# A change to a kernel

A Trainium2 kernel in raw Bass. Each change is traced through the code before it is run; then its result is given, and at the end why.

## The inputs

From the reference program:

~~~python
D_MODEL = 1024
BATCH = 1
SEQ = 2048
DEPTH = 1
DEC_BATCH = 8
DEC_SEQ = 8
PAST_LEN = 4096
PAGE_SIZE = 128
HEAD_DIM = 64
H_A = 4
H_B = 6
H_C = 6
D_A = H_A * HEAD_DIM
D_B = H_B * HEAD_DIM
D_C = H_C * HEAD_DIM
D_MIX = D_A + D_B + D_C
D_FF = 4 * D_MODEL
DILATIONS = ((128, 1), (512, 4), (2048, 16))
MAX_WINDOW = 2048
BLK = 128
MLSTM_CHUNK = 128
RMS_EPS = 1e-6
SB_BIAS_INIT = -8.0
PROJ_SIZES = (D_A, D_A, D_A, D_A, H_A, H_A, D_B, D_B, D_B, D_C, D_C, D_C)
PROJ_COLS = sum(PROJ_SIZES)
kernel_name = 'hymba_mlstm_dilated_stickbreaking_step'
_drawn_inputs = setup_inputs
def setup_inputs(seed: int = 0) -> dict:
    key = jax.random.key(seed)
    ks = jax.random.split(key, 24)
    nrm = jax.random.normal
    n_pages = PAST_LEN // PAGE_SIZE
    n_phys = (DEC_BATCH * n_pages * 5) // 4
    wb = min(MAX_WINDOW, PAST_LEN)
    page_table = jax.random.permutation(ks[9], n_phys)[:DEC_BATCH * n_pages]
    page_table = page_table.reshape(DEC_BATCH, n_pages).astype(jnp.int32)
    return {
        'x_prompt': nrm(ks[0], (BATCH, SEQ, D_MODEL), jnp.float32),
        'x_sample': nrm(ks[1], (DEC_BATCH, DEC_SEQ, D_MODEL), jnp.float32),
        'state_mlstm_c': 0.1 * nrm(ks[2], (DEPTH, DEC_BATCH, H_A, HEAD_DIM, HEAD_DIM), jnp.float32),
        'state_mlstm_n': 0.5 * nrm(ks[3], (DEPTH, DEC_BATCH, H_A, HEAD_DIM), jnp.float32),
        'state_mlstm_m': 0.5 * nrm(ks[4], (DEPTH, DEC_BATCH, H_A), jnp.float32),
        'cache_win_k': nrm(ks[5], (DEPTH, DEC_BATCH, wb, H_B, HEAD_DIM), jnp.float32),
        'cache_win_v': nrm(ks[6], (DEPTH, DEC_BATCH, wb, H_B, HEAD_DIM), jnp.float32),
        'cache_sb_k': nrm(ks[7], (DEPTH, n_phys, PAGE_SIZE, H_C, HEAD_DIM), jnp.float32),
        'cache_sb_v': nrm(ks[8], (DEPTH, n_phys, PAGE_SIZE, H_C, HEAD_DIM), jnp.float32),
        'page_table': page_table,
        'w_in': nrm(ks[10], (DEPTH, D_MODEL, PROJ_COLS), jnp.float32) * D_MODEL ** -0.5,
        'b_igate': 0.1 * nrm(ks[11], (DEPTH, H_A), jnp.float32),
        'b_fgate': 3.0 + 0.1 * nrm(ks[12], (DEPTH, H_A), jnp.float32),
        'b_sb': SB_BIAS_INIT + 0.1 * nrm(ks[21], (DEPTH, H_C), jnp.float32),
        'g_mlstm': 1.0 + 0.05 * nrm(ks[13], (DEPTH, D_A), jnp.float32),
        'w_out': nrm(ks[14], (DEPTH, D_MIX, D_MODEL), jnp.float32) * D_MIX ** -0.5,
        'g_pre_mix': 1.0 + 0.05 * nrm(ks[15], (DEPTH, D_MODEL), jnp.float32),
        'g_post_mix': 1.0 + 0.05 * nrm(ks[16], (DEPTH, D_MODEL), jnp.float32),
        'g_pre_mlp': 1.0 + 0.05 * nrm(ks[17], (DEPTH, D_MODEL), jnp.float32),
        'g_post_mlp': 1.0 + 0.05 * nrm(ks[18], (DEPTH, D_MODEL), jnp.float32),
        'w_up': nrm(ks[19], (DEPTH, D_MODEL, D_FF), jnp.float32) * D_MODEL ** -0.5,
        'w_down': nrm(ks[20], (DEPTH, D_FF, D_MODEL), jnp.float32) * D_FF ** -0.5,
    }
def setup_inputs(seed=0):
    import zlib
    import numpy as np
    out = dict(_drawn_inputs(seed))
    spreads = {}
    factors = {'b_sb': 8.0}
    for name, (base, spread) in spreads.items():
        noise = np.random.default_rng([zlib.crc32(name.encode()), seed]).standard_normal(out[name].shape)
        drawn = base * np.exp(spread * noise) if base else spread * noise
        out[name] = __import__('jax').numpy.asarray(drawn.astype(out[name].dtype))
    for name, factor in factors.items():
        out[name] = (out[name] * factor).astype(out[name].dtype)
    return out
~~~

## The kernel

This version passes the check below. Parts that the changes do not touch are left out, as marked.

~~~python
from contextlib import ExitStack
import concourse.bass as bass
from concourse import mybir
F32 = mybir.dt.float32
F32R = mybir.dt.float32r
I32 = mybir.dt.int32
ALU = mybir.AluOpType
ACT = mybir.ActivationFunctionType
AX = mybir.AxisListType
P = 128
D = 1024
KD = D // P
# ... lines 13 to 15 left out
SEQ = 2048
NT = SEQ // P
DB, DT = 8, 8
NS = DB * DT
TP = SEQ + P
FF = 4 * D
KF = FF // P
WIN = 2048
# ... lines 24 to 43 left out
    def sb(self, name, shape, dt=F32):
        return self.ctx.enter_context(self.nc.sbuf_tensor(f"{self.phase}_{name}", shape, dt))
    def ps(self, name, shape):
        return self.ctx.enter_context(self.nc.psum_tensor(f"{self.phase}_{name}", shape, F32))
    def sem(self, name):
        self.sems.append(self.nc.alloc_semaphore(f"{self.phase}_{name}"))
        return self.sems[-1]
# ... lines 51 to 53 left out
def wait_apart(eng, sem, value, passed):
    eng.wait_ge(sem, value)
    eng.sem_inc(passed, 1)
# ... lines 57 to 70 left out
        ident = m.sb("ident", [P, P])
        X = [m.sb(f"X{i}", [P, D]) for i in range(2)]
# ... lines 73 to 79 left out
        eps = m.sb("eps", [P, 1])
# ... lines 81 to 85 left out
        consts = m.sem("consts")
        x_in = [m.sem(f"x_in{i}") for i in range(2)]
        h_in = [m.sem(f"h_in{i}") for i in range(3)]
# ... lines 89 to 91 left out
        wh_ok = m.sem("wh_ok")
        wl_ok = m.sem("wl_ok")
        turned = m.sem("turned")
# ... lines 95 to 140 left out
            def weights(p, k):
                a, e = PASSES[p][0][0], PASSES[p][2][1]
                w = p * KD + k
                if w >= 2:
                    sp.wait_ge(wl_ok, w - 1)
                sp.dma_start(WS[k % 2][:, 0:e - a], A["w_in"][k * P:(k + 1) * P, a:e]).then_inc(ws_in[k % 2], 16)
# ... lines 147 to 245 left out
            def weights(p, k):
                w = p * KD + k
                n = PASSES[p][2][1] - PASSES[p][0][0]
                dve.wait_ge(wh_ok, w + 1)
                dve.scalar_tensor_tensor(out=WL[p % 2][:, k, 0:n], in0=WS[k % 2][:, 0:n], scalar=g_pre[:, k:k + 1],
                                         in1=WH[p % 2][:, k, 0:n].bitcast(F32), op0=ALU.mult, op1=ALU.subtract).then_inc(wl_ok, 1)
# ... lines 252 to 322 left out
    CH = 512
# ... lines 324 to 328 left out
    U = len(units)
# ... lines 330 to 345 left out
        ident = m.sb("ident", [P, P])
# ... lines 347 to 352 left out
        ZP = [m.ps(f"ZP{i}", [P, CH]) for i in range(NB_)]
        YP = [m.ps(f"YP{i}", [P, CH]) for i in range(2)]
        consts = m.sem("consts")
        pads = m.sem("pads")
        passed = m.sem("passed")
# ... lines 358 to 363 left out
        zc_ok = m.sem("zc_ok")
# ... lines 365 to 367 left out
        s_ok = m.sem("s_ok")
# ... lines 369 to 372 left out
        y_out = [m.sem(f"y_out{i}") for i in range(2)]
# ... lines 374 to 427 left out
            def weights(g, u):
                c, k, h, a = units[u]
                act.wait_ge(arg_ok, g * U + u + 1 + NL)
                act.wait_ge(av_ok, g * U + u - NA_ + 1 + AV0)
                act.activation(T[u % NA_][:, a:CH], ZP[u % NB_][:, a:CH], ACT.Exp, bias=bh[:, h:h + 1]).then_inc(a_ok, 1)
            def store(g, c):
                act.wait_ge(yc_ok, g * 4 + c + 3)
                act.dma_start(S["yT"][bass.ds(g + 5, 1), :, c * CH:(c + 1) * CH].rearrange("a p t -> p (a t)"), YS[c % 2][:, :]).then_inc(y_out[c % 2], 16)
# ... lines 436 to 536 left out
def dilated_prompt_phase(nc, A, S, O):
# ... lines 538 to 560 left out
        for trips, first, prev, rows, before in bodies:
# ... lines 562 to 568 left out
    with ExitStack() as ctx:
        m = Mem(nc, ctx, "pb")
        X = [m.sb(f"X{i}", [P, 3, HB // 2, P]) for i in range(4)]
# ... lines 572 to 576 left out
        OT = [m.sb(f"OT{i}", [P, OUTW]) for i in range(2)]
        nm = [m.sb(f"nm{i}", [P, HB]) for i in range(2)]
        mask = m.sb("mask", [P, 256])
        ident = m.sb("ident", [P, P])
        TP_ = m.ps("TP", [P, 2, 512])
        SP = [m.ps(f"SP{i}", [P, 3, 512]) for i in range(2)]
        consts = m.sem("consts")
        zero_ok = m.sem("zero_ok")
        passed, passed_dve, passed_pool = m.sem("passed"), m.sem("passed_dve"), m.sem("passed_pool")
        x_in = [m.sem(f"x_in{i}") for i in range(4)]
# ... lines 587 to 589 left out
        s_ok = m.sem("s_ok")
# ... lines 591 to 735 left out
def dilated_merge_phase(nc, A, S, O):
    W = NB + 2 * HB
    G0 = NA // P
    with ExitStack() as ctx:
        m = Mem(nc, ctx, "pm")
        R = [m.sb(f"R{i}", [P, 3, W]) for i in range(2)]
# ... lines 742 to 746 left out
        Y = [m.sb(f"Y{i}", [P, NB]) for i in range(2)]
        YT = [m.sb(f"YT{i}", [P, 3, P]) for i in range(2)]
        ident = m.sb("ident", [P, P])
        YP = m.ps("YP", [P, 3, P])
        consts = m.sem("consts")
        passed = m.sem("passed")
# ... lines 753 to 758 left out
        y_out = [m.sem(f"y_out{i}") for i in range(2)]
        block = ctx.enter_context(nc.Block())
        STEPS = 11
# ... lines 762 to 835 left out
    R = NS if sample else P
# ... lines 837 to 839 left out
        X = [m.sb(f"X{i}", [P, QB]) for i in range(2)]
        QT = [m.sb(f"QT{i}", [P, 2, R]) for i in range(2)]
        KZ = [m.sb(f"KZ{i}", [P, 2, 2, R]) for i in range(2)]
        bias = m.sb("bias", [P, 2 * HA])
        gm = m.sb("gm", [P, NA])
        eps = m.sb("eps", [P, 1])
        ident, tri, ones, last = (m.sb(x, [P, P]) for x in ("ident", "tri", "ones", "last"))
# ... lines 847 to 889 left out
        x_in = [m.sem(f"x_in{i}") for i in range(2)]
        passed, passed_dve = m.sem("passed"), m.sem("passed_dve")
        y_out = m.sem("y_out")
# ... lines 893 to 967 left out
            def chunk(t, s):
                if not sample:
                    wait_apart(sp, ok["done"], t + 1, passed)
                load(t, s)
# ... lines 972 to 976 left out
            def chunk(t, s):
                x, n = X[s], t + 1
                r = slice(0, R)
                def run(out, in_, func, after, name, **kw):
                    act.wait_ge(ok[after], n)
                    act.activation(out, in_, func, **kw).then_inc(ok[name], 1)
                act.wait_ge(ok["done"], t + 2)
                run(ex[r, :], nf[r, :], ACT.Exp, "nf", "ex")
                run(sp_[r, :], ex[r, :], ACT.Ln, "ex", "sp", bias=1.0)
                run(OG[r, :], x[r, OA:OA + NA], ACT.Exp, "nf", "og", scale=-1.0)
                run(EX[r, :, :], EX[r, :, :], ACT.Exp, "wx", "wex")
                act.wait_ge(ok["ngs"], n)
                for h in range(HA):
                    ins = act.activation(DD[r, h, :], AM[r, h, :], ACT.Exp, bias=ng[r, h:h + 1])
                ins.then_inc(ok["dec"], 1)
                run(EE[r, :, :], EE[r, :, :], ACT.Exp, "ee", "eex")
                run(ST[r, :, :], pA[r, :, 0:R], ACT.Copy, "st", "stc")
                run(rs[r, :], r1[r, :], ACT.Ln, "ssq", "ln", scale=1.0 / HD, bias=eps[r, :])
                run(rs[r, :], rs[r, :], ACT.Exp, "ln", "rsq", scale=-0.5)
                act.wait_ge(ok["done"], t + 3)
                cols = t * P + row0
                for c in range(2 if sample else 1):
                    act.dma_start(S["yT"][0:2, :, bass.ds(cols + c * NS, R)].rearrange("g p t -> p g t"), YT[:, :, :]).then_inc(y_out, 16)
                act.wait_ge(y_out, (t + 1) * 16 + (16 if sample else 0))
                act.sem_inc(ok["drain"], 1)
# ... lines 1002 to 1212 left out
def dilated_sample_phase(nc, A, S, O):
    PAIRS, HT_, TL = 3, 2 * DT, 10
    C = PAIRS * HT_
    with ExitStack() as ctx:
# ... lines 1217 to 1227 left out
        Z = m.sb("Z", [P, TL + 1, C])
# ... lines 1229 to 1234 left out
        ident = m.sb("ident", [P, P])
        ones = m.sb("ones", [P, P])
        KTP = [m.ps(f"KTP{i}", [P, 4, P]) for i in range(4)]
        ZP = m.ps("ZP", [P, TL, C])
        SP = m.ps("SP", [P, 512])
        YP = m.ps("YP", [P, PAIRS, HT_])
# ... lines 1241 to 1243 left out
        passed, passed_pe = m.sem("passed"), m.sem("passed_pe")
        kv_in = [m.sem(f"kv_in{i}") for i in range(2)]
        y_out = m.sem("y_out")
# ... lines 1247 to 1361 left out
            def turn(b, s):
                pe.wait_ge(kv_in[s], (b - s) * 112 + 224)
                for j in range(8):
                    pe.wait_ge(ok["kt_a" if j % 2 == 0 else "kt_v"], b * 4 + j // 2 + 1)
                    for i in range(4 if j < 7 else 2):
                        x = 4 * j + i
                        ins = pe.transpose(KTP[j % 4][:, i, :], K[s][:, x // PAIRS, x % PAIRS * P:(x % PAIRS + 1) * P], ident[:, :])
                    ins.then_inc(ok["kt_ps"], 1)
# ... lines 1370 to 1396 left out
def stick_sample_phase(nc, A, S, O):
    NP, PAIRS, HT_ = 8, 3, 2 * DT
    NG, C = PAGES // NP, PAIRS * HT_
    with ExitStack() as ctx:
# ... lines 1401 to 1414 left out
        SL = [m.sb(f"SL{i}", [P, NP + 1, C]) for i in range(2)]
        AR = m.sb("AR", [P, NP, C])
        T = [m.sb(f"T{i}", [P, NP, C]) for i in range(2)]
        SI = m.sb("SI", [P, DB, C])
# ... lines 1419 to 1421 left out
        ident = m.sb("ident", [P, P])
# ... lines 1423 to 1425 left out
        ZP = m.ps("ZP", [P, NP, C])
        AP_ = m.ps("AP", [P, NP, C])
        YP = [m.ps(f"YP{i}", [P, PAIRS, HT_]) for i in range(2)]
        consts = m.sem("consts")
        t_in = m.sem("t_in")
        passed = m.sem("passed")
# ... lines 1432 to 1443 left out
        zc_ok = m.sem("zc_ok")
# ... lines 1445 to 1447 left out
        s_ok = m.sem("s_ok")
# ... lines 1449 to 1453 left out
        y_out = m.sem("y_out")
# ... lines 1455 to 1467 left out
        def _(pool):
# ... lines 1469 to 1476 left out
            pool.affine_select(out=ntri[:, :], in_=ntri[:, :], compare_op=ALU.is_ge, fill=0.0, base=0,
                               pattern=[[-1, P]], channel_multiplier=1).then_inc(consts, 1)
            pool.wait_ge(consts, 3)
            new = maskn[:, :, :].rearrange("p b (h t) -> p b h t", h=2)
            pool.affine_select(out=new, in_=new, compare_op=ALU.is_ge, fill=NEG, base=0,
                               pattern=[[-DT, DB], [0, 2], [0, DT]], channel_multiplier=1).then_inc(consts, 1)
            pool.wait_ge(consts, 4)
            pool.affine_select(out=new, in_=new, compare_op=ALU.is_gt, fill=NEG, base=0,
                               pattern=[[DT, DB], [0, 2], [1, DT]], channel_multiplier=-1).then_inc(consts, 1)
# ... lines 1486 to 1510 left out
        def _(act):
# ... lines 1512 to 1519 left out
            def weights(n, s):
                act.wait_ge(ar_ok, n + 2)
                act.activation(T[s][:, :, :], AR[:, :, :], ACT.Exp).then_inc(a_ok, 1)
# ... lines 1523 to 1543 left out
        def _(dve):
# ... lines 1545 to 1583 left out
            def output(b, q_next):
                dve.wait_ge(av_ok, (b + 1) * NG + 2)
                for h in range(2):
                    half = slice(h * HD, (h + 1) * HD)
                    src = YP[0][half, :, h * DT:(h + 1) * DT]
# ... lines 1589 to 1594 left out
            def group(b, q, n, nxt):
# ... lines 1596 to 1604 left out
                if q == 0:
                    src = SI[:, bass.ds(b, 1), :].rearrange("p a c -> p (a c)")
                else:
                    src = SL[1 - s][:, NP, :]
# ... lines 1609 to 1664 left out
            def transpose(b, q, n, banks):
                s = q % 2
                for j in banks:
                    if j == 0:
                        pe.wait_ge(k_in[s], (b * (NG // 2) + q // 2) * (16 * NP) + 16 * NP)
                    pe.wait_ge(kt_a if j % 2 == 0 else kt_v, n * 3 + j // 2 + 1)
                    for i in range(4):
                        x = 4 * j + i
                        ins = pe.transpose(KTP[(6 * q + j) % 4][:, i, :], KP[s][:, x // PAIRS, x % PAIRS * P:(x % PAIRS + 1) * P], ident[:, :])
                    ins.then_inc(kt_ps, 1)
# ... lines 1675 to 1697 left out
def mix_out_phase(nc, A, S, O):
    with ExitStack() as ctx:
        m = Mem(nc, ctx, "p3")
        W = m.sb("W", [P, KD, D])
        g_post = m.sb("g_post", [P, D])
        g_mlp = m.sb("g_mlp", [P, KD])
        eps = m.sb("eps", [P, 1])
        ident = m.sb("ident", [P, P])
        Y = [m.sb(f"Y{i}", [P, KD, P]) for i in range(2)]
        X = [m.sb(f"X{i}", [P, D]) for i in range(2)]
# ... lines 1708 to 1710 left out
        H = [m.sb(f"H{i}", [P, KD, P]) for i in range(2)]
        sq = m.sb("sq", [P, D])
        st = [m.sb(f"st{i}", [P, 6]) for i in range(2)]
        Z = [m.ps(f"Z{i}", [P, 2, 512]) for i in range(2)]
        HP = m.ps("HP", [P, 2, 512])
        w_in = m.sem("w_in")
        consts = m.sem("consts")
        passed = m.sem("passed")
        y_in = [m.sem(f"y_in{i}") for i in range(2)]
        z_ok = m.sem("z_ok")
        sq_ok = m.sem("sq_ok")
        root_ok = m.sem("root_ok")
        rec_ok = m.sem("rec_ok")
# ... lines 1724 to 1726 left out
        turned = m.sem("turned")
# ... lines 1728 to 1737 left out
        def _(sp):
# ... lines 1739 to 1742 left out
            def load(t, s):
                cols = bass.ds(t * P, P)
# ... lines 1745 to 1752 left out
            def step(t, s, i, more=True):
                if more:
                    nxt = sp.snap((t + 2) * P) if not isinstance(t, int) else (t + 2) * P
# ... lines 1756 to 1772 left out
        def _(pool):
# ... lines 1774 to 1776 left out
            pool.memset(eps[:, :], EPS).then_inc(consts, 1)
            pool.memset(ident[:, :], 0.0).then_inc(consts, 1)
            pool.wait_ge(consts, 34)
            pool.affine_select(out=ident[:, :], in_=ident[:, :], compare_op=ALU.not_equal, fill=1.0, base=0,
                               pattern=[[-1, P]], channel_multiplier=1).then_inc(consts, 1)
        @block.scalar
        def _(act):
            act.wait_ge(consts, 35)
            def step(t, s, i):
                act.wait_ge(z_ok, t + 1)
                act.activation(sq[:, :], Z[s][:, :, :].rearrange("p a b -> p (a b)"), ACT.Square, accum_out=st[s][:, 0:1]).then_inc(sq_ok, 1)
                act.wait_ge(sq_ok, 2 * t + 1)
                act.activation(st[s][:, 1:2], st[s][:, 0:1], ACT.Sqrt, scale=1.0 / D, bias=eps[:, :]).then_inc(root_ok, 1)
                act.wait_ge(x1_ok, t + 1)
                act.activation(sq[:, :], X1[s][:, :], ACT.Square, accum_out=st[s][:, 3:4]).then_inc(sq_ok, 1)
                act.wait_ge(sq_ok, 2 * t + 2)
                act.activation(st[s][:, 4:5], st[s][:, 3:4], ACT.Sqrt, scale=1.0 / D, bias=eps[:, :]).then_inc(root_ok, 1)
            steps(act, step)
        @block.vector
        def _(dve):
            dve.sem_inc(h_ok, 1)
            dve.wait_ge(consts, 35)
            def step(t, s, i):
                dve.wait_ge(root_ok, 2 * t + 1)
                dve.reciprocal(st[s][:, 2:3], st[s][:, 1:2]).then_inc(rec_ok, 1)
                dve.wait_ge(rec_ok, 2 * t + 1)
                dve.scalar_tensor_tensor(out=V[:, :], in0=Z[s][:, :, :].rearrange("p a b -> p (a b)"), scalar=st[s][:, 2:3],
                                         in1=g_post[:, :], op0=ALU.mult, op1=ALU.mult).then_inc(v_ok, 1)
# ... lines 1805 to 1810 left out
                dve.tensor_tensor(X1[s][:, :], V[:, :], X[s][:, :], ALU.add).then_inc(x1_ok, 1)
                dve.wait_ge(root_ok, 2 * t + 2)
                dve.reciprocal(st[s][:, 5:6], st[s][:, 4:5]).then_inc(rec_ok, 1)
                dve.wait_ge(rec_ok, 2 * t + 2)
                dve.tensor_scalar(XN[s][:, :], X1[s][:, :], st[s][:, 5:6], None, ALU.mult).then_inc(xn_ok, 1)
                dve.wait_ge(turned, t + 1)
# ... lines 1817 to 1823 left out
        def _(pe):
# ... lines 1825 to 1827 left out
            def project(t, s, i):
                pe.wait_ge(y_in[s], 32 * i + 32 + (16 if isinstance(t, int) and t == NT else 0))
                pe.wait_ge(v_ok, t + 1)
                for h in range(2):
                    for k in range(KD):
                        ins = pe.matmul(Z[s][:, h, :], Y[s][:, k, :], W[:, k, h * 512:h * 512 + 512], start=(k == 0), stop=(k == KD - 1))
                ins.then_inc(z_ok, 1)
            def turn(t, s):
                pe.wait_ge(xn_ok, t + 1)
                pe.wait_ge(h_ok, t + 1)
                for k in range(KD):
                    ins = pe.transpose(HP[:, k // 4, (k % 4) * P:(k % 4 + 1) * P], XN[s][:, k * P:(k + 1) * P], ident[:, :])
                ins.then_inc(turned, 1)
            project(0, 0, 0)
            with pe.Fori(0, NT // 2 - 1) as i:
                for s in range(2):
                    project(i * 2 + s + 1, 1 - s, i + s)
                    turn(i * 2 + s, s)
            project(NT - 1, 1, NT // 2 - 1)
            turn(NT - 2, 0)
            project(NT, 0, NT // 2)
# ... lines 1849 to 1877 stand in the diff
        h_in = m.sem("h_in")
        x_in = m.sem("x_in")
        g_in = m.sem("g_in")
        hh_ok = m.sem("hh_ok")
        hl_ok = m.sem("hl_ok")
        wh_ok = m.sem("wh_ok")
# ... lines 1884 to 2093 stand in the diff
        ("xh", (NT + 1, P, D)),
        ("xl", (NT + 1, P, D)),
        ("qkT", (GROUPS, P, TP)),
        ("br", (3, SEQ, NB + 2 * HB)),
        ("yT", (KD, P, TP)),
        ("x1", (TP, D)),
        ("hT", (KD, P, TP)))}
    project_phase(nc, A, S, O)
    stick_prompt_phase(nc, A, S, O)
    dilated_prompt_phase(nc, A, S, O)
    dilated_merge_phase(nc, A, S, O)
    mlstm_chunks(nc, A, S, O, False)
    mlstm_chunks(nc, A, S, O, True)
    dilated_sample_phase(nc, A, S, O)
    stick_sample_phase(nc, A, S, O)
    mix_out_phase(nc, A, S, O)
    mlp_phase(nc, A, S, O)
_INS = [("x_prompt", "x_prompt", (SEQ, D)), ("x_sample", "x_sample", (NS, D)),
        ("state_c", "state_mlstm_c", (DB, HA, HD, HD)), ("state_n", "state_mlstm_n", (DB, HA, HD)),
        ("state_m", "state_mlstm_m", (DB, HA)),
        ("cache_win_k", "cache_win_k", (DB, WIN, NB)), ("cache_win_v", "cache_win_v", (DB, WIN, NB)),
        ("cache_sb_k", "cache_sb_k", (-1, PAGE, NC)), ("cache_sb_v", "cache_sb_v", (-1, PAGE, NC)),
        ("page_table", "page_table", (DB, PAGES)),
        ("w_in", "w_in", (D, COLS)), ("b_igate", "b_igate", (HA,)), ("b_fgate", "b_fgate", (HA,)), ("b_sb", "b_sb", (HC,)),
        ("g_mlstm", "g_mlstm", (NA,)), ("w_out", "w_out", (D, D)),
        ("g_pre_mix", "g_pre_mix", (D,)), ("g_post_mix", "g_post_mix", (D,)),
        ("g_pre_mlp", "g_pre_mlp", (D,)), ("g_post_mlp", "g_post_mlp", (D,)),
# ... lines 2121 to 2133 left out
    arrays, A, O = {}, {}, {}
# ... lines 2135 to 2140 left out
    for name, shape, _ in _OUTS:
        O[name] = nc.dram_tensor(f"out_{name}", shape, F32, kind="ExternalOutput").ap()
# ... lines 2143 to 2145 left out
~~~

## The check

Each version is built for the chip and then run in the instruction-level simulator with its race detector on. The run must end, and the outputs must be finite and agree with the reference within bounds. A version can fail by a data race, a semaphore race, a deadlock, NaN or inf, wrong values, a read of memory that it has not written, or a refusal by the build. The simulator fills memory that was never written with NaN and refuses most reads of bytes that still belong to an earlier tile.

## Change 1, to the kernel above

~~~diff
--- before.py
+++ after.py
@@ -1849,29 +1849,46 @@
             turn(NT - 1, 1)
             turn(NT, 0)
 def mlp_phase(nc, A, S, O):
-    CH, NCH = 512, SEQ // 512
-    assert 2 * NCH == DB
-    RU, RD = 2, 4
+    CH = 424
+    TOKENS = SEQ + NS
+    NCH = -(-TOKENS // CH)
+    N = [min(CH, TOKENS - c * CH) for c in range(NCH)]
+    RU, RD, RS, RT = 2, 4, 3, 3
+    TQ = 4
+    STEPS = 2 * KF
+    NEXT = 40
+    def tiles(c):
+        out, t = [], c * CH
+        while t < min(c * CH + CH, SEQ):
+            rows = min(P, c * CH + N[c] - t, SEQ - t)
+            out.append((t - c * CH, rows, O["y_prompt"][t:t + rows, :]))
+            t += rows
+        if c == NCH - 1:
+            out.append((SEQ - c * CH, NS, O["y_sample"][:, :]))
+        return out
+    assert all(len(tiles(c)) == TQ for c in range(NCH))
     with ExitStack() as ctx:
         m = Mem(nc, ctx, "p4")
         g_post = m.sb("g_post", [P, D])
         eps = m.sb("eps", [P, 1])
+        ident = m.sb("ident", [P, P])
         WU = [m.sb(f"WU{i}", [P, KD, P]) for i in range(RU)]
         WUH = [m.sb(f"WUH{i}", [P, KD, P], F32R) for i in range(RU)]
         WUL = [m.sb(f"WUL{i}", [P, KD, P], F32R) for i in range(RU)]
-        WD = [m.sb(f"WD{i}", [P, CH]) for i in range(RD)]
-        H = m.sb("H", [P, KD, CH])
+        WD = m.sb("WD", [P, RD, 512])
+        WDH = [m.sb(f"WDH{i}", [P, 512], F32R) for i in range(RS)]
+        WDL = [m.sb(f"WDL{i}", [P, 512], F32R) for i in range(RS)]
+        HZ = m.sb("HZ", [P, KD, CH])
         HI = m.sb("HI", [P, KD, CH], F32R)
         LO = m.sb("LO", [P, KD, CH], F32R)
-        U = m.sb("U", [P, KF, CH])
-        Z = [m.sb(f"Z{i}", [P, D]) for i in range(4)]
-        X = [m.sb(f"X{i}", [P, D]) for i in range(4)]
-        sq = m.sb("sq", [P, 512])
-        st = [m.sb(f"st{i}", [P, 5]) for i in range(4)]
-        UP = [m.ps(f"UP{i}", [P, CH]) for i in range(4)]
-        ZP = [m.ps(f"ZP{i}", [P, 512]) for i in range(4)]
+        UH = m.sb("UH", [P, KF, CH], F32R)
+        UL = m.sb("UL", [P, KF, CH], F32R)
+        R = [m.sb(f"R{i}", [P, CH]) for i in range(RT)]
+        X = m.sb("X", [P, D])
+        Y = m.sb("Y", [P, D])
+        st = [m.sb(f"st{i}", [P, 3]) for i in range(2)]
+        PS = [m.ps(f"PS{i}", [P, 2, 512]) for i in range(4)]
         consts = m.sem("consts")
-        passed = m.sem("passed")
         moved = m.sem("moved")
         wu_in = [m.sem(f"wu_in{i}") for i in range(RU)]
         wd_in = [m.sem(f"wd_in{i}") for i in range(RD)]
@@ -1884,210 +1901,312 @@
         wl_ok = m.sem("wl_ok")
         dh_ok = m.sem("dh_ok")
         dl_ok = m.sem("dl_ok")
+        up_ok = m.sem("up_ok")
         r_ok = m.sem("r_ok")
-        up_ok = m.sem("up_ok")
-        u_ok = m.sem("u_ok")
-        dn_step = m.sem("dn_step")
-        zsq_ok = m.sem("zsq_ok")
-        zc_ok = m.sem("zc_ok")
-        sum_ok = m.sem("sum_ok")
+        s_ok = m.sem("s_ok")
+        uh_ok = m.sem("uh_ok")
+        ul_ok = m.sem("ul_ok")
+        dn_ok = m.sem("dn_ok")
+        za_ok = m.sem("za_ok")
+        zv_ok = m.sem("zv_ok")
+        turned = m.sem("turned")
+        sq_ok = m.sem("sq_ok")
         root_ok = m.sem("root_ok")
         rec_ok = m.sem("rec_ok")
         zn_ok = m.sem("zn_ok")
         y_ok = m.sem("y_ok")
         y_out = m.sem("y_out")
-        y_free = m.sem("y_free")
         block = ctx.enter_context(nc.Block())
+        def bank(c, i):
+            return PS[2 * (c % 2) + i // 2][:, i % 2, :]
+        def turned_tile(c, q):
+            return PS[(2 * (c % 2) + q) % 4] if c == NCH - 1 else PS[2 * (c % 2) + q % 2]
+        def x_tile(c, q):
+            if c < NCH - 1 or q == 0:
+                return X[:, :]
+            if q < 3:
+                return WU[q - 1][:, :, :].rearrange("p k n -> p (k n)")
+            return WD[:, 0:2, :].rearrange("p a n -> p (a n)")
         @block.sync
         def _(sp):
-            def up(c, f, slot, used):
-                sp.wait_ge(used, c * KF + f + 1)
-                sp.dma_start(WU[slot][:, :, :], A["w_up"][:, bass.ds(f * P, P)].rearrange("(k p) n -> p k n", p=P)).then_inc(wu_in[slot], 16)
-            def down(c, h, f, slot):
-                sp.wait_ge(dl_ok, (c * 2 + h) * KF + f + 1)
-                sp.dma_start(WD[slot][:, :], A["w_down"][bass.ds(f * P, P), bass.ds(h * 512, 512)]).then_inc(wd_in[slot], 16)
-            def chunk(c, used):
-                with sp.Fori(0, KF // RU) as j:
-                    for q in range(RU):
-                        up(c, j * RU + q, q, used)
-                for h in range(2):
-                    with sp.Fori(0, KF // RD) as j:
-                        for q in range(RD):
-                            down(c, h, j * RD + q, q)
-            with sp.Fori(0, NCH) as c:
-                chunk(c, wl_ok)
-            chunk(NCH, up_ok)
+            def up(c, f):
+                u = c * KF + f
+                if u >= RU:
+                    sp.wait_ge(wl_ok, u + 1 - RU)
+                sp.dma_start(WU[u % RU][:, :, :], A["w_up"][:, f * P:(f + 1) * P].rearrange("(k p) n -> p k n", p=P)).then_inc(wu_in[u % RU], 16)
+            def down(c, j):
+                g, (h, f) = c * STEPS + j, divmod(j, KF)
+                if g >= RD:
+                    sp.wait_ge(dl_ok, g + 1 - RD)
+                sp.dma_start(WD[:, g % RD, :], A["w_down"][f * P:(f + 1) * P, h * 512:h * 512 + 512]).then_inc(wd_in[g % RD], 16)
+            def load_h(c, k, n):
+                sp.dma_start(HZ[:, k:k + n, 0:N[c]], S["hT"][k:k + n, :, c * CH:c * CH + N[c]].rearrange("g p t -> p g t")).then_inc(h_in, 16)
+            def load_x(c, q):
+                off, rows, _ = tiles(c)[q]
+                sp.dma_start(x_tile(c, q)[0:rows, :], S["x1"][c * CH + off:c * CH + off + rows, :]).then_inc(x_in, 16)
+            def store(c, q):
+                _, rows, dst = tiles(c)[q]
+                sp.wait_ge(y_ok, c * TQ + q + 1)
+                sp.dma_start(dst, x_tile(c, q)[0:rows, :]).then_inc(y_out, 16)
+            for k in range(0, KD, 2):
+                load_h(0, k, 2)
+                if k < 2 * RU:
+                    up(0, k // 2)
+            for c in range(NCH):
+                for f in range(KF):
+                    if f >= RU:
+                        up(c, f)
+                    if c and f >= 2 and (f - 2) % 3 == 0:
+                        q = (f - 2) // 3
+                        if 1 <= q <= TQ:
+                            store(c - 1, q - 1)
+                        if q < TQ:
+                            if (c - 1) * TQ + q:
+                                sp.wait_ge(y_out, 16 * ((c - 1) * TQ + q))
+                            load_x(c - 1, q)
+                    if f == 16 and c + 1 < NCH:
+                        sp.wait_ge(hl_ok, (c + 1) * KD)
+                        if c:
+                            sp.wait_ge(turned, c * TQ)
+                        load_h(c + 1, 0, KD)
+                    if f == 27:
+                        for j in range(RD):
+                            down(c, j)
+                for j in range(STEPS):
+                    if j + RD < STEPS:
+                        down(c, j + RD)
+                    if j == NEXT and c + 1 < NCH:
+                        up(c + 1, 0)
+                        up(c + 1, 1)
+                    if j == NEXT and c + 1 == NCH:
+                        sp.wait_ge(y_out, 16 * c * TQ)
+                        load_x(c, 0)
+                        sp.wait_ge(wl_ok, NCH * KF)
+                        load_x(c, 1)
+                        load_x(c, 2)
+            sp.wait_ge(dl_ok, NCH * STEPS)
+            load_x(NCH - 1, TQ - 1)
+            for q in range(TQ):
+                store(NCH - 1, q)
+            sp.wait_ge(y_out, 16 * NCH * TQ)
         @block.gpsimd
         def _(pool):
             pool.memset(eps[:, :], EPS).then_inc(consts, 1)
-            for q in range(RU):
-                pool.sem_inc(up_ok, 1)
-            pool.sem_inc(dn_step, RD)
-            with pool.Fori(0, NCH) as c:
-                with pool.Fori(0, KF // RU) as j:
-                    for q in range(RU):
-                        wait_apart(pool, wu_in[q], (c * (KF // RU) + j) * 16 + 16, passed)
-                        wait_apart(pool, up_ok, c * KF + j * RU + q + 1, passed)
-                        pool.tensor_copy(WUH[q][:, :, :], WU[q][:, :, :]).then_inc(wh_ok, 1)
+            pool.memset(ident[:, :], 0.0).then_inc(consts, 1)
+            pool.wait_ge(consts, 2)
+            pool.affine_select(out=ident[:, :], in_=ident[:, :], compare_op=ALU.not_equal, fill=1.0, base=0,
+                               pattern=[[-1, P]], channel_multiplier=1).then_inc(consts, 1)
+            def weights(c, f):
+                u = c * KF + f
+                pool.wait_ge(wu_in[u % RU], (u // RU + 1) * 16)
+                if u >= RU:
+                    pool.wait_ge(up_ok, u + 1 - RU)
+                pool.tensor_copy(WUH[u % RU][:, :, :], WU[u % RU][:, :, :]).then_inc(wh_ok, 1)
+            def hidden(c, f):
+                u = c * KF + f
+                pool.wait_ge(s_ok, u + 1)
+                pool.tensor_copy(UH[:, f, 0:N[c]], R[u % RT][:, 0:N[c]]).then_inc(uh_ok, 1)
+            for f in range(RU):
+                weights(0, f)
+            for c in range(NCH):
+                for f in range(KF):
+                    if f + RU < KF:
+                        weights(c, f + RU)
+                    hidden(c, f)
+                if c + 1 < NCH:
+                    for f in range(RU):
+                        weights(c + 1, f)
         @block.scalar
         def _(act):
-            act.sem_inc(y_free, 1)
-            act.sem_inc(r_ok, 4)
-            act.sem_inc(zsq_ok, 4)
             act.dma_start(g_post[:, :], row_bcast(A["g_post_mlp"], P)).then_inc(g_in, 16)
-            act.wait_ge(consts, 1)
-            def load_h(c, n):
-                act.wait_ge(hl_ok, c * (KD // 2))
-                act.dma_start(H[:, :, 0:n], S["hT"][:, :, bass.ds(c * CH, n)].rearrange("g p t -> p g t")).then_inc(h_in, 16)
-            def move(b, j):
-                rows = (WIN - DT) // (KF // RD)
+            act.wait_ge(consts, 3)
+            def move(i):
+                b, j = divmod(i, 8)
+                rows = (WIN - DT) // 8
                 for dst, src in (("s_wk", "cache_win_k"), ("s_wv", "cache_win_v")):
-                    to = O[dst][bass.ds(b, 1), bass.ds(j * rows, rows), :].rearrange("b (a w) c -> (b a) (w c)", w=5)
-                    of = A[src][bass.ds(b, 1), bass.ds(j * rows + DT, rows), :].rearrange("b (a w) c -> (b a) (w c)", w=5)
+                    to = O[dst][b:b + 1, j * rows:(j + 1) * rows, :].rearrange("b (a w) c -> (b a) (w c)", w=5)
+                    of = A[src][b:b + 1, j * rows + DT:(j + 1) * rows + DT, :].rearrange("b (a w) c -> (b a) (w c)", w=5)
                     act.dma_start(to, of).then_inc(moved, 16)
-            def high_h(c, n):
-                act.wait_ge(h_in, c * 16 + 16)
-                for k in range(0, KD, 2):
-                    act.activation(HI[:, k:k + 2, 0:n], H[:, k:k + 2, 0:n], ACT.Copy).then_inc(hh_ok, 1)
-            def load_x(c, tiles):
-                for q in range(tiles):
-                    act.dma_start(X[q][:, :], S["x1"][bass.ds(c * CH + q * P, P), :]).then_inc(x_in, 16)
-            def chunk(c, tiles, n, nxt, dst, rows):
-                with act.Fori(0, KF // 4) as j:
-                    for q in range(4):
-                        f = j * 4 + q
-                        u = U[:, bass.ds(f, 1), 0:n].rearrange("p a n -> p (a n)")
-                        wait_apart(act, up_ok, c * KF + f + 1 + RU, passed)
-                        act.activation(u, UP[q][:, 0:n], ACT.Relu).then_inc(r_ok, 1)
-                        wait_apart(act, r_ok, c * KF + f + 1 + 4, passed)
-                        act.activation(u, u, ACT.Square).then_inc(u_ok, 1)
-                if nxt:
-                    load_h(c + 1, nxt[1])
-                wait_apart(act, up_ok, c * KF + KF + RU, passed)
-                wait_apart(act, u_ok, c * KF + KF, passed)
-                for h in range(2):
-                    with act.Fori(0, KF // RD) as j:
-                        if n == CH:
-                            move(c * 2 + h, j)
-                        for q in range(RD):
-                            wait_apart(act, dn_step, (c * 2 + h) * KF + j * RD + q + 1, passed)
-                            wait_apart(act, wd_in[q], ((c * 2 + h) * (KF // RD) + j) * 16 + 16, passed)
-                            u = U[:, bass.ds(j * RD + q, 1), 0:n].rearrange("p a n -> p (a n)")
-                            act.activation(HI[:, q, 0:n], u, ACT.Copy)
-                            act.activation(HI[:, RD + q, :], WD[q][:, :], ACT.Copy).then_inc(dh_ok, 1)
-                    for q in range(tiles):
-                        act.wait_ge(dn_step, (c * 2 + h + 1) * KF + RD)
-                        act.wait_ge(zsq_ok, c * 8 + h * tiles + q + 4)
-                        act.activation(sq[:, :], ZP[q][:, :], ACT.Square, accum_out=st[q][:, h:h + 1]).then_inc(zsq_ok, 1)
-                if nxt and nxt[1] == CH:
-                    high_h(c + 1, nxt[1])
-                for q in range(tiles):
-                    act.wait_ge(sum_ok, c * 4 + q + 1)
-                    act.activation(st[q][:, 3:4], st[q][:, 2:3], ACT.Sqrt, scale=1.0 / D, bias=eps[:, :]).then_inc(root_ok, 1)
-                for q in range(tiles):
-                    act.wait_ge(y_ok, c * 4 + q + 1)
-                    act.dma_start(dst(c, q), Z[q][0:rows, :]).then_inc(y_out, 16)
-                if nxt:
-                    load_x(c + 1, nxt[0])
-                act.wait_ge(y_out, c * 64 + 16 * tiles)
-                act.sem_inc(y_free, 1)
-            to_prompt = lambda c, q: O["y_prompt"][bass.ds(c * CH + q * P, P), :]
-            act.dma_start(H[:, :, :], S["hT"][:, :, 0:CH].rearrange("g p t -> p g t")).then_inc(h_in, 16)
-            load_x(0, 4)
-            high_h(0, CH)
-            with act.Fori(0, NCH - 1) as c:
-                chunk(c, 4, CH, (4, CH), to_prompt, P)
-            chunk(NCH - 1, 4, CH, (1, P), to_prompt, P)
-            chunk(NCH, 1, P, None, lambda c, q: O["y_sample"][:, :], NS)
-            act.wait_ge(moved, 16 * 2 * DB * (KF // RD))
+            def high_h(c, k):
+                act.wait_ge(h_in, 16 * (k // 2 + 1) if c == 0 else 16 * (KD // 2 + c))
+                if c:
+                    act.wait_ge(up_ok, c * KF)
+                act.activation(HI[:, k, 0:N[c]], HZ[:, k, 0:N[c]], ACT.Copy).then_inc(hh_ok, 1)
+            def hidden(c, f):
+                u = c * KF + f
+                r = R[u % RT][:, 0:N[c]]
+                act.wait_ge(up_ok, u + 1)
+                if u >= RT:
+                    act.wait_ge(ul_ok, u + 1 - RT)
+                act.activation(r, bank(c, f % 4)[:, 0:N[c]], ACT.Relu).then_inc(r_ok, 1)
+                act.wait_ge(r_ok, u + 1)
+                act.activation(r, r, ACT.Square).then_inc(s_ok, 1)
+            def high_down(c, j):
+                g = c * STEPS + j
+                act.wait_ge(wd_in[g % RD], (g // RD + 1) * 16)
+                if g >= RS:
+                    act.wait_ge(dn_ok, g + 1 - RS)
+                act.activation(WDH[g % RS][:, :], WD[:, g % RD, :], ACT.Copy).then_inc(dh_ok, 1)
+            def evict(c, h):
+                act.wait_ge(dn_ok, c * STEPS + (h + 1) * KF)
+                if h == 0 and c + 1 < NCH:
+                    act.wait_ge(hl_ok, (c + 2) * KD)
+                for i in (0, 2):
+                    act.activation(HZ[:, 4 * h + i, 0:N[c]], bank(c + 1 - h, i)[:, 0:N[c]], ACT.Copy).then_inc(za_ok, 1)
+            def square(c, q):
+                t = c * TQ + q
+                rows = tiles(c)[q][1]
+                act.wait_ge(turned, t + 1)
+                if t:
+                    act.wait_ge(y_ok, t)
+                act.activation(Y[0:rows, :], turned_tile(c, q)[0:rows, :, :].rearrange("p a b -> p (a b)"), ACT.Square,
+                               accum_out=st[t % 2][0:rows, 0:1]).then_inc(sq_ok, 1)
+                act.wait_ge(sq_ok, t + 1)
+                act.activation(st[t % 2][0:rows, 1:2], st[t % 2][0:rows, 0:1], ACT.Sqrt, scale=1.0 / D,
+                               bias=eps[0:rows, :]).then_inc(root_ok, 1)
+            for k in range(KD):
+                high_h(0, k)
+            moves = 0
+            for c in range(NCH):
+                for f in range(KF):
+                    hidden(c, f)
+                    if c and f >= 3 and (f - 3) % 3 == 0 and (f - 3) // 3 < TQ:
+                        square(c - 1, (f - 3) // 3)
+                    if f == 28:
+                        for j in range(RS):
+                            high_down(c, j)
+                for j in range(STEPS):
+                    if j == KF:
+                        evict(c, 0)
+                    if j + RS < STEPS:
+                        high_down(c, j + RS)
+                    if j < 2 * KD and j % 2 and c + 1 < NCH:
+                        high_h(c + 1, j // 2)
+                    if j % 4 == 2 and moves < 8 * DB:
+                        move(moves)
+                        moves += 1
+                evict(c, 1)
+            for q in range(TQ):
+                square(NCH - 1, q)
+            assert moves == 8 * DB
+            act.wait_ge(moved, 16 * 2 * 8 * DB)
         @block.vector
         def _(dve):
-            dve.sem_inc(wl_ok, RU)
-            dve.sem_inc(dl_ok, RD)
-            dve.sem_inc(zc_ok, 4)
+            def low_h(c, k):
+                dve.wait_ge(hh_ok, c * KD + k + 1)
+                dve.tensor_tensor(LO[:, k, 0:N[c]], HZ[:, k, 0:N[c]], HI[:, k, 0:N[c]].bitcast(F32), ALU.subtract).then_inc(hl_ok, 1)
+            def weights(c, f):
+                u = c * KF + f
+                dve.wait_ge(wh_ok, u + 1)
+                dve.tensor_tensor(WUL[u % RU][:, :, :], WU[u % RU][:, :, :], WUH[u % RU][:, :, :].bitcast(F32), ALU.subtract).then_inc(wl_ok, 1)
+            def hidden(c, f):
+                u = c * KF + f
+                dve.wait_ge(uh_ok, u + 1)
+                dve.tensor_tensor(UL[:, f, 0:N[c]], R[u % RT][:, 0:N[c]], UH[:, f, 0:N[c]].bitcast(F32), ALU.subtract).then_inc(ul_ok, 1)
+            def low_down(c, j):
+                g = c * STEPS + j
+                dve.wait_ge(dh_ok, g + 1)
+                dve.tensor_tensor(WDL[g % RS][:, :], WD[:, g % RD, :], WDH[g % RS][:, :].bitcast(F32), ALU.subtract).then_inc(dl_ok, 1)
+            def evict(c, h):
+                dve.wait_ge(dn_ok, c * STEPS + (h + 1) * KF)
+                for i in (1, 3):
+                    dve.tensor_copy(HZ[:, 4 * h + i, 0:N[c]], bank(c + 1 - h, i)[:, 0:N[c]]).then_inc(zv_ok, 1)
+            def finish(c, q):
+                t = c * TQ + q
+                rows = tiles(c)[q][1]
+                s = st[t % 2]
+                dve.wait_ge(root_ok, t + 1)
+                dve.reciprocal(s[0:rows, 2:3], s[0:rows, 1:2]).then_inc(rec_ok, 1)
+                dve.wait_ge(rec_ok, t + 1)
+                dve.scalar_tensor_tensor(out=Y[0:rows, :], in0=turned_tile(c, q)[0:rows, :, :].rearrange("p a b -> p (a b)"), scalar=s[0:rows, 2:3],
+                                         in1=g_post[0:rows, :], op0=ALU.mult, op1=ALU.mult).then_inc(zn_ok, 1)
+                dve.wait_ge(zn_ok, t + 1)
+                dve.wait_ge(x_in, 16 * (t + 1) if c < NCH - 1 else 16 * NCH * TQ)
+                dve.tensor_tensor(x_tile(c, q)[0:rows, :], Y[0:rows, :], x_tile(c, q)[0:rows, :], ALU.add).then_inc(y_ok, 1)
+            for k in range(KD):
+                low_h(0, k)
+                if k == 1:
+                    weights(0, 0)
+            weights(0, 1)
             dve.wait_ge(g_in, 16)
-            def split_h(c, n):
-                for k in range(0, KD, 2):
-                    dve.wait_ge(hh_ok, c * (KD // 2) + k // 2 + 1)
-                    dve.tensor_tensor(LO[:, k:k + 2, 0:n], H[:, k:k + 2, 0:n], HI[:, k:k + 2, 0:n].bitcast(F32), ALU.subtract).then_inc(hl_ok, 1)
-            def split_up(c, f, q):
-                dve.wait_ge(wh_ok, c * KF + f + 1)
-                dve.tensor_tensor(WUL[q][:, :, :], WU[q][:, :, :], WUH[q][:, :, :].bitcast(F32), ALU.subtract).then_inc(wl_ok, 1)
-            def start(c, n):
-                split_h(c, n)
-                for q in range(RU):
-                    split_up(c, q, q)
-            def chunk(c, n, tiles, nxt):
-                if n == CH:
-                    with dve.Fori(1, KF // RU) as j:
-                        for q in range(RU):
-                            split_up(c, j * RU + q, q)
-                wait_apart(dve, y_free, c + 1, passed)
-                for h in range(2):
-                    with dve.Fori(0, KF // RD) as j:
-                        for q in range(RD):
-                            wait_apart(dve, dh_ok, (c * 2 + h) * KF + j * RD + q + 1, passed)
-                            u = U[:, bass.ds(j * RD + q, 1), 0:n].rearrange("p a n -> p (a n)")
-                            dve.tensor_tensor(LO[:, q, 0:n], u, HI[:, q, 0:n].bitcast(F32), ALU.subtract)
-                            dve.tensor_tensor(LO[:, RD + q, :], WD[q][:, :], HI[:, RD + q, :].bitcast(F32), ALU.subtract).then_inc(dl_ok, 1)
-                    for q in range(tiles):
-                        dve.wait_ge(zsq_ok, c * 8 + h * tiles + q + 1 + 4)
-                        dve.tensor_copy(Z[q][:, h * 512:h * 512 + 512], ZP[q][:, :]).then_inc(zc_ok, 1)
-                if nxt:
-                    start(c + 1, CH)
-                dve.wait_ge(x_in, c * 64 + 16 * tiles)
-                dve.wait_ge(zc_ok, c * 8 + 2 * tiles + 4)
-                for q in range(tiles):
-                    dve.tensor_tensor(st[q][:, 2:3], st[q][:, 0:1], st[q][:, 1:2], ALU.add).then_inc(sum_ok, 1)
-                for q in range(tiles):
-                    n4 = c * 4 + q + 1
-                    dve.wait_ge(root_ok, n4)
-                    dve.reciprocal(st[q][:, 4:5], st[q][:, 3:4]).then_inc(rec_ok, 1)
-                    dve.wait_ge(rec_ok, n4)
-                    dve.scalar_tensor_tensor(out=Z[q][:, :], in0=Z[q][:, :], scalar=st[q][:, 4:5],
-                                             in1=g_post[:, :], op0=ALU.mult, op1=ALU.mult).then_inc(zn_ok, 1)
-                    dve.wait_ge(zn_ok, n4)
-                    dve.tensor_tensor(Z[q][:, :], Z[q][:, :], X[q][:, :], ALU.add).then_inc(y_ok, 1)
-            start(0, CH)
-            with dve.Fori(0, NCH - 1) as c:
-                chunk(c, CH, 4, CH)
-            chunk(NCH - 1, CH, 4, None)
-            chunk(NCH, P, 1, None)
+            for c in range(NCH):
+                for f in range(KF):
+                    if f + RU < KF:
+                        weights(c, f + RU)
+                    hidden(c, f)
+                    if c and f >= 3 and (f - 3) % 3 == 0 and (f - 3) // 3 < TQ:
+                        finish(c - 1, (f - 3) // 3)
+                    if f == 28:
+                        for j in range(RS):
+                            low_down(c, j)
+                for j in range(STEPS):
+                    if j == KF:
+                        evict(c, 0)
+                    if j + RS < STEPS:
+                        low_down(c, j + RS)
+                    if j < 2 * KD and j % 2 and c + 1 < NCH:
+                        low_h(c + 1, j // 2)
+                    if j == NEXT + 16 and c + 1 < NCH:
+                        for f in range(RU):
+                            weights(c + 1, f)
+                evict(c, 1)
+            for q in range(TQ):
+                finish(NCH - 1, q)
         @block.tensor
         def _(pe):
             def product(out, hi, lo, rhi, rlo, first, last):
                 pe.matmul(out, hi, rhi, start=first, stop=False)
                 pe.matmul(out, hi, rlo, start=False, stop=False)
                 return pe.matmul(out, lo, rhi, start=False, stop=last)
-            def chunk(c, n, tiles):
-                with pe.Fori(0, KF // 4) as j:
-                    for q in range(4):
-                        w = q % RU
-                        pe.wait_ge(r_ok, c * KF + j * 4 + q + 1)
-                        if n == CH:
-                            pe.wait_ge(hl_ok, c * (KD // 2) + KD // 2)
-                            pe.wait_ge(wl_ok, c * KF + j * 4 + q + 1 + RU)
-                        else:
-                            pe.wait_ge(h_in, c * 16 + 16)
-                            pe.wait_ge(wu_in[w], (c * (KF // RU) + j * (4 // RU) + q // RU) * 16 + 16)
-                        for k in range(KD):
-                            if n == CH:
-                                ins = product(UP[q][:, 0:n], WUH[w][:, k, :], WUL[w][:, k, :], HI[:, k, 0:n], LO[:, k, 0:n], k == 0, k == KD - 1)
-                            else:
-                                ins = pe.matmul(UP[q][:, 0:n], WU[w][:, k, :], H[:, k, 0:n], start=(k == 0), stop=(k == KD - 1))
-                        ins.then_inc(up_ok, 1)
-                for h in range(2):
-                    pe.wait_ge(zc_ok, c * 8 + h * tiles + 4)
-                    for f in range(KF):
-                        pe.wait_ge(dl_ok, (c * 2 + h) * KF + f + 1 + RD)
-                        s = f % RD
-                        for q in range(tiles):
-                            rows = slice(q * P, q * P + P)
-                            ins = product(ZP[q][:, :], HI[:, s, rows], LO[:, s, rows], HI[:, RD + s, :], LO[:, RD + s, :], f == 0, f == KF - 1)
-                        ins.then_inc(dn_step, 1)
-            with pe.Fori(0, NCH) as c:
-                chunk(c, CH, 4)
-            chunk(NCH, P, 1)
+            def up(c, f):
+                u = c * KF + f
+                pe.wait_ge(wl_ok, u + 1)
+                if f >= 4:
+                    pe.wait_ge(r_ok, u - 3)
+                elif c:
+                    pe.wait_ge(za_ok, (c - 1) * 4 + 2)
+                    pe.wait_ge(zv_ok, (c - 1) * 4 + 2)
+                for k in range(KD):
+                    if f == 0:
+                        pe.wait_ge(hl_ok, c * KD + k + 1)
+                    ins = product(bank(c, f % 4)[:, 0:N[c]], WUH[u % RU][:, k, :], WUL[u % RU][:, k, :], HI[:, k, 0:N[c]], LO[:, k, 0:N[c]],
+                                  k == 0, k == KD - 1)
+                ins.then_inc(up_ok, 1)
+            def down(c, j):
+                g, (h, f) = c * STEPS + j, divmod(j, KF)
+                if h == 0:
+                    pe.wait_ge(ul_ok, c * KF + f + 1)
+                pe.wait_ge(dl_ok, g + 1)
+                if j == 0 and c:
+                    pe.wait_ge(zn_ok, c * TQ)
+                if j == KF:
+                    pe.wait_ge(r_ok, (c + 1) * KF)
+                for i in range(4):
+                    cols = slice(i * P, i * P + P)
+                    ins = product(bank(c + 1 - h, i)[:, 0:N[c]], WDH[g % RS][:, cols], WDL[g % RS][:, cols], UH[:, f, 0:N[c]], UL[:, f, 0:N[c]],
+                                  f == 0, f == KF - 1)
+                ins.then_inc(dn_ok, 1)
+            def turn(c, q):
+                off, rows, _ = tiles(c)[q]
+                t = c * TQ + q
+                pe.wait_ge(za_ok, c * 4 + 4)
+                pe.wait_ge(zv_ok, c * 4 + 4)
+                if c < NCH - 1 and q >= 2:
+                    pe.wait_ge(zn_ok, t - 1)
+                out = turned_tile(c, q)
+                for k in range(KD):
+                    ins = pe.transpose(out[0:rows, k // 4, (k % 4) * P:(k % 4 + 1) * P], HZ[:, k, off:off + rows], ident[:, :])
+                ins.then_inc(turned, 1)
+            pe.wait_ge(consts, 3)
+            for c in range(NCH):
+                for f in range(KF):
+                    up(c, f)
+                    if c and f >= 1 and (f - 1) % 3 == 0 and (f - 1) // 3 < TQ:
+                        turn(c - 1, (f - 1) // 3)
+                for j in range(STEPS):
+                    down(c, j)
+            for q in range(TQ):
+                turn(NCH - 1, q)
 def build(nc, A, O):
     S = {name: nc.dram_tensor(f"scratch_{name}", shape, F32).ap() for name, shape in (
         ("nat", (TP, NATC)),
~~~

### Trace

1. The hunks in order.
 - Constants: `CH = 424`, `TOKENS` = 2112, `NCH` = 5, `N` = 424 four times then 416; `tiles(c)`; rings `RU, RD, RS, RT` = 2, 4, 3, 3.
 - Memory: `WD`, `WDH`, `WDL`, `HZ`, `UH`, `UL`, `R`, `X`, `Y`, `ident`; PSUM becomes four two-bank tiles `PS`.
 - Semaphores: `s_ok`, `uh_ok`, `ul_ok`, `dn_ok`, `za_ok`, `zv_ok`, `turned`, `sq_ok` arrive; `passed`, `u_ok`, `dn_step`, `zsq_ok`, `zc_ok`, `sum_ok`, `y_free` go.
 - Sync queue: all loads and stores except `g_post` and the cache moves.
 - GpSimd: identity, `WUH`, `UH`. Scalar: `HI`, relu, square, `WDH`, half the evictions, norms, moves. Vector: low parts, other evictions, finishing. Tensor: `up`, `down`, `turn`.

2. Shapes. `tiles(0)` gives rows 128, 128, 128, 40. `tiles(4)` starts at 1696: 128, 128, 96, then 64 sample rows at offset 352, token 2048. Each list has four entries, so the assertion holds. The reads of `hT` end at 2112, inside `TP` = 2176.

3. SBUF bytes per partition: `g_post` 4096, `eps` 4, `ident` 512, the three weight pairs 24576, `WD` 8192, `WDH` and `WDL` 12288, `HZ`/`HI`/`LO` 3 x 13568 = 40704, `UH`/`UL` 108544, `R` 5088, `X` and `Y` 8192, `st` 24. The sum is 212220. The Trainium skill's SBUF page gives 224 KiB less 16 KiB of scratch, about 208 KiB. A few hundred bytes remain, so small padding fits. PSUM is 4 x 2 banks, exactly eight.

4. PSUM banks. `up(c)` uses set c%2, `down` with h=0 the other set, h=1 set c%2 again.
 - Reuse in `up`: `pe.wait_ge(r_ok, u - 3)` covers the relu of u-4; for f<4 the `za_ok`/`zv_ok` waits at (c-1)*4+2 cover `evict(c-1, 0)`, which emptied that set.
 - `down` at j=0 waits `zn_ok` c*4, so every turned tile of chunk c-1 has been read. At j=32 it waits `r_ok` (c+1)*32.
 - `turn` waits four counts of each eviction semaphore per chunk, and for q>=2 `zn_ok` t-1, the finish of tile t-2. In the last chunk four different `PS` tiles serve.
 - Scalar evicts banks 0 and 2, Vector 1 and 3, so the two never share a bank there. Square and finish of one tile are separated by `root_ok`.

5. `HZ` holds H, then the transposed Z. For c=1 the load at f=16 of chunk 0 waits `hl_ok` 8. For c=2 it waits `hl_ok` 16 and `turned` 4, so all turns that read Z are done. `evict(c, 0)` on Scalar waits `hl_ok` (c+2)*8. Vector has no such wait, but its `dn_ok` wait requires `dl_ok` counts which Vector itself issued after its `low_h`, and `low_h` waited for Scalar's `hh_ok`. `HI` is rewritten only after `up_ok` c*32. These close.

6. Weight rings. `WU`: `up` waits `wl_ok` u-1, meaning unit u-2 was split. `WUH`: GpSimd waits `up_ok` u-1. `WD`: the load waits `dl_ok` g-3, thus unit g-4. `WDH`: `dn_ok` g-2, thus unit g-3. `wu_in[slot]` and `wd_in[slot]` each have at most one DMA in flight, because those waits prove the slot's previous load arrived. `R`: `ul_ok` u-2 covers u-3. `UH` for the next chunk follows `up_ok` u+1, and TensorE completes matmuls in program order by the Trainium skill's TensorE page, so all `down` reads are over.

7. Could the interleaving deadlock? GpSimd weights(f+2) need `up_ok` of f only. At f=28 Scalar needs `WD` loads issued at SP f=27, which need `wl_ok` through weight 25. PE's `down` at j=32 needs relus only. At c=1, q=2: SP load at f=8 needs the store of q=1, finished by Vector at f=6; SP reaches f=8 with weight 6, split at Vector f=4. `evict(c, 0)` needs `dn_ok` 32, and high and low parts exist through j=34. SP's `up(c+1, 0)` at j=40 needs only the old chunk's splits. No cycle is found.

8. Norm and store. `square` waits `y_ok` t before reusing `Y` and `st[t % 2]`. `load_x` at c=1, q=0 has no predecessor; later ones wait `y_out` for all stores issued so far. The last chunk puts tiles in `WU` after `wl_ok` 160 and in `WD` after `dl_ok` 320, and finish waits the full `x_in` total 320. Stores wait `y_ok` and the end waits the full `y_out` 320. Moves: 8 x 255 = 2040 rows, 255 = 5 x 51; 80 chances for 64 moves.

9. Initial H load. SP issues, with no wait at all:
 `for k in range(0, KD, 2): load_h(0, k, 2)`, interleaved with `up(0, 0)` and `up(0, 1)`, whose `u >= RU` test is false. So four DMAs, into planes 0-1, 2-3, 4-5 and 6-7, are in flight together, every one with `.then_inc(h_in, 16)`.
 Scalar waits in `high_h`: `act.wait_ge(h_in, 16 * (k // 2 + 1) if c == 0 else ...)`, that is 16, 16, 32, 32, 48, 48, 64, 64.
 Is 16 proof that planes 0-1 landed? A second DMA may have contributed part of that count.

10. Does issue on one queue close it? No: the Trainium skill's DMA page states that completion is not FIFO per issuing engine, and that when two DMAs in flight share one semaphore, a wait for 16*(k+1) can pass before DMA k has landed, since the later DMA's engine completions fill the count. Only the wait for 64 is a full total. No other semaphore orders planes 0-5 before `act.activation(HI[:, k, 0:N[c]], HZ[:, k, 0:N[c]], ACT.Copy)`. The waits at 16, 32 and 48 can therefore be met by different increments.

11. Is the same shape elsewhere in the diff? `x_in` and `y_out` with several DMAs in flight are waited only at totals; `moved` is awaited once at its total. Later `h_in` values, 80, 96, 112, 128, each have one new DMA and follow the 64. The removed code loaded the first H in one DMA and waited 16. So step 9 is the only intermediate wait.

12. Forecast: slots, banks, shapes and progress hold, with SBUF tight but sufficient. The one fault is the first chunk's `h_in`: partial waits against four unordered DMAs, met at the very start of the phase. A detector that tracks which increments satisfy a wait should report it as a semaphore race before the data itself matters. The remaining doubt is whether it treats DMAs of one queue as completing in order.

Verdict before the run: it fails with a semaphore race (chance of passing: 27 in 100).

### Result

The version failed with a semaphore race.

~~~text
SemaphoreRace: Activation (I-20271) waits for semaphore $108 p4_h_in >= 16, which can be met by SP (I-18412) (incremented it to 16) and also by SP (I-18417) (incremented it to 64): on hardware the wait may pass after either.
~~~

## Trying a fix

Step 9 found this, and step 10 argued it: the message's p4_h_in >= 16 is the first wait in `high_h`, and SP's I-18412 and I-18417 are two of the four loads. The repair must wait for a total no subset can reach: 64.

~~~diff
--- before.py
+++ after.py
@@ -2029,5 +2029,5 @@
                     act.dma_start(to, of).then_inc(moved, 16)
             def high_h(c, k):
-                act.wait_ge(h_in, 16 * (k // 2 + 1) if c == 0 else 16 * (KD // 2 + c))
+                act.wait_ge(h_in, 16 * (KD // 2 + c))
                 if c:
                     act.wait_ge(up_ok, c * KF)
~~~

For chunk 0 the wait becomes 64, which needs all four loads; SP issues them without waiting on Scalar, so no cycle arises. The next load waits `hl_ok` 8, behind every chunk 0 wait, and each later value, 80 to 128, adds one ordered load. The other DMA semaphores are waited at totals or with one load in flight. No memory or count is added. The remaining risk is a fault in the large rewrite that the early stop hid. Chance of passing: 87 in 100.

The patched version passed the check.

The passing run confirms that the wait for 64 closes the race and that no later fault stops the version; the patched version was not run on a chip. The patch cures the fault but adds more order than needed: every copy into `HI` for chunk 0 now waits for all eight planes. The wait for 64 was not the only possible repair, as the try's "must" has it: one semaphore for each of the four loads would let each copy wait for its own pair of planes alone. The wait for 64 gives up the overlap of the first copies and splits with the later initial loads. The printed code shows no other place to mend.

## Why change 1 failed

The deciding rule is on the Trainium skill's DMA page: completion is not FIFO per issuing engine, and DMAs in flight that share a semaphore can fill each other's count. By the same page the values on a chip could be wrong too: Scalar could copy, and Vector split, planes of `HZ` that had not landed (not run).

The old kernel loaded its first `H` in one DMA and waited 16, so that wait was already a full total.

The trace in hindsight. The forecast of a semaphore race was right. Steps 9 and 10 decided it, and both hold. One clause of step 7 is too narrow: `down` at j=32 does not need "relus only", since `pe.wait_ge(dl_ok, g + 1)` holds for every j. The step's count of high and low parts through j=34 covers that wait, so its conclusion stands. The clause that GpSimd's weights(f+2) need `up_ok` of f only likewise leaves out `pool.wait_ge(wu_in[u % RU], (u // RU + 1) * 16)`; the load behind it has as its own wait the one for the split of weight f, which Vector issues earlier, so that wait adds no cycle. The recount agrees: 212220 SBUF bytes, `h_in` values 80 to 128 for later chunks, 80 chances for 64 moves, `x_in` and `y_out` totals of 320. Step 12's doubt, whether the detector takes DMAs of one queue as completing in order, is settled by the failing run: it does not. The closures on space, banks and progress agree with the patched version, which changes one wait only.

To carry over. When a change splits one load into several DMAs that count on one semaphore, check each wait below the sum of what may be in flight; even when one queue issues them all, a partial wait is sound only if every increment it does not count is ordered after the wait or after the increments it counts. Otherwise wait for the full total, or give each DMA its own semaphore.
